# Two transformer layers with gated feed-forward blocks and a multi-branch attention mixer

A Trainium2 kernel in raw Bass, and a series of changes to it. Each change is traced through the code, then its result is given.

Each of two layers runs a gated feed-forward block, a mixer with several attention branches and a second feed-forward block. SP streams weights as numbered slabs into three slots of `raw`; ScalarE rounds each slab into `whi`, VectorE writes the remainder into `wlo`, and TensorE forms the products with these slabs from three matmuls over the two parts. The counters `raw_in`, `hi_done`, `lo_done` and `slab_used` order a slab from load to last use, each wait being computed from the slab number. Activations from `x` are transposed into banks of `ps`, scaled by the norm's gain and split in the same way into `ht_hi` and `ht_lo`, ordered by `xt_ps`, `hth` and `htl`. GpSimd computes the norm factors and part of the gating, and VectorE's mixer steps are counted in `v_step`.

## The inputs

The reference program's inputs, by name, type and shape:

~~~text
x: float32 [1, 256, 1024]
ffn1_norm: float32 [2, 1024]
ffn1_w_gate: float32 [2, 1024, 2816]
ffn1_w_up: float32 [2, 1024, 2816]
ffn1_w_down: float32 [2, 2816, 1024]
mix_norm: float32 [2, 1024]
w_in: float32 [2, 1024, 5852]
cmp_pos_k: float32 [2, 32, 64]
cmp_w1_k: float32 [2, 2048, 128]
cmp_w2_k: float32 [2, 128, 64]
cmp_pos_v: float32 [2, 32, 64]
cmp_w1_v: float32 [2, 2048, 128]
cmp_w2_v: float32 [2, 128, 64]
w_branch_a: float32 [2, 256, 1024]
w_branch_b: float32 [2, 256, 1024]
w_branch_c: float32 [2, 512, 1024]
w_out: float32 [2, 1024, 1024]
ffn2_norm: float32 [2, 1024]
ffn2_w_gate: float32 [2, 1024, 2816]
ffn2_w_up: float32 [2, 1024, 2816]
ffn2_w_down: float32 [2, 2816, 1024]
final_norm: float32 [1024]
~~~

## The kernel

This version passes the check below. Parts that the changes do not touch are left out, as marked.

~~~python
from contextlib import ExitStack
import numpy as np
import concourse.bass as bass
from concourse import mybir
F32 = mybir.dt.float32
F32R = mybir.dt.float32r
BF16 = mybir.dt.bfloat16
ALU = mybir.AluOpType
ACT = mybir.ActivationFunctionType
AX_X = mybir.AxisListType.X
ds = bass.ds
P = 128
SEQ, D, DFF, DEPTH = 256, 1024, 2816, 2
NT = SEQ // P
KD = D // P
HD = 64
EPS = 1e-6
ATT_SCALE = HD ** -0.5
IDX_SCALE = (4 * HD) ** -0.5
TOPK = SEQ // 4
NCMP, CMP_STRIDE, CMP_BLOCK = 15, 16, 32
CPAD = 16
BIG = 1e30
FILL = -3.0e38
TAKEN = -3.4e38
A_Q, A_K, A_V, I_Q, I_K, I_W = 0, 256, 320, 384, 640, 704
B_Q, B_K, B_V, C_Q = 708, 964, 1220, 1476
C_KC, C_VC, C_KS, C_VS, C_KW, C_VW, C_G, M_G = 1988, 2116, 2244, 2372, 2500, 2628, 2756, 2780
NPROJ = M_G
LASTU = NPROJ - 5 * 512
SLAB = 2048
FSTEP = 256
NSTEP = DFF // FSTEP
FFN_SLABS = 3 * NSTEP
MIX_SLABS = 33
LAYER_SLABS = 2 * FFN_SLABS + MIX_SLABS
M_LAST = ((10, 0, 3), (11, 3, 3), (12, 6, 2))
M_BR, M_WO = 25, 29
QBLK = {"A": 0, "I": 2, "B": 4, "R": 6}
KBLK = {"A": 0, "I": 1, "B": 2, "S": 4, "W": 6}
NQB, NKB, NRB = 10, 8, 18
ROPE = {
# ... lines 43 to 49 left out
FILLS = [((0, 1), ("qs", 0), ("qs", 1)), ((2, 3), ("k", 0), ("q", 2)), ((4, 5), ("q", 3), ("k", 1)),
# ... lines 51 to 53 left out
NFILL = len(FILLS) + 2
T1 = 5
SCORE_ORDER = [(1, 0), (0, 1), (3, 0), (2, 1), (1, 1), (0, 0), (3, 1), (2, 0)]
PAIRS = ["I", "C", "B", "S0", "W0", "S1", "W1", "A"]
ENDS = ["B", "W0", "W1", "A"]
SLOTS = [0, 1, 2, 3, 4, 5, 6, None, 7, None]
def pair_at(e):
    return SLOTS[e] if 0 <= e < len(SLOTS) else None
FIRST = [(0, 0, 1), (0, 1, 1), (0, 2, 2), (1, 0, 1), (1, 1, 1), (1, 2, 2), (2, 0, 2), (2, 2, 2)]
PIECE = {p[:2]: n for n, p in enumerate([p for p in FIRST if p[1] + p[2] < 4])}
X_PARTS = ((0, 256), (256, 256), (512, 512))
LAST_ORDER = [0, 2, 1, 3]
V_STEPS = 220
SETUP_WARM, SETUP_G = 1, 18
def build(nc, x_in, ffn1_w_gate, ffn1_w_up, ffn1_w_down, w_in, cmp_w1_k, cmp_w2_k, cmp_w1_v, cmp_w2_v,
# ... lines 69 to 71 left out
    with ctx:
        def sb(name, shape, dt=F32):
            return ctx.enter_context(nc.sbuf_tensor(name, shape, dt))
        def sem(name):
            return ctx.enter_context(nc.semaphore(name))
# ... lines 77 to 143 left out
        ps = ctx.enter_context(nc.psum_tensor("ps", [P, 8, 512], F32))
        def gain(l, n, k):
            c = (n % 3 * DEPTH + l + n // 3) * KD + k
            return cols[:, c:c + 1]
        def pos_c(l, v):
            c = 3 * DEPTH * KD + (v * DEPTH + l) * 16
            return cols[:, c:c + 16]
        def w2k(l):
            return w2_all[:, l, 0:2, :].rearrange("p a b -> p (a b)")
        def w2v(l):
            return w2_all[:, l, 2, :]
        raw_in = [sem(f"raw_in{n}") for n in range(3)]
        hi_done = sem("hi_done")
        lo_done = sem("lo_done")
        slab_used = sem("slab_used")
        waited = sem("waited")
        x_in_sb = [sem(f"x_in{n}") for n in range(3)]
        zeros_in = sem("zeros_in")
        first_in = [sem(f"first_in{n}") for n in range(len(FIRST) - 3)]
        first_hi = sem("first_hi")
        head_ps = sem("head_ps")
        first_lo = sem("first_lo")
        warmed = sem("warmed")
        rows_in = sem("rows_in")
        tables_in = sem("tables_in")
        setup_pe = sem("setup_pe")
        setup_v = sem("setup_v")
        setup_g = sem("setup_g")
        setup_w = sem("setup_w")
        w1_in = [sem(f"w1_in{v}") for v in range(2)]
# ... lines 174 to 208 left out
        last_msq = sem("last_msq")
        last_rstd = sem("last_rstd")
        xg_done = sem("xg_done")
        scaled_out = [sem(f"scaled_out{m}") for m in range(4)]
        at_step = {}
        def ends(l, f):
            return l == DEPTH - 1 and f == 1
        def first_bank(f):
            return 6 if f else 4
        def head_block(l, n, b):
            return l == n == 0 and b < 2
        def turned_x(l, n, k, banks):
            if head_block(l, n, k // 2):
                return ps[:, (2, 3, 6, 1)[k], 0:SEQ]
            return ps[:, banks[(k // 2) % 2], (k % 2) * SEQ:(k % 2 + 1) * SEQ]
        def of(s):
            return s if isinstance(s, tuple) else (0, s)
        def slot(s):
            return of(s)[1] % 3
        def wait_raw(eng, l, s):
            i, c = of(s)
            eng.wait_ge(raw_in[c % 3], l * (32 * LAYER_SLABS // 3) + i * 32 + 32 * (c // 3 + 1))
        def wait_used(eng, l, s):
            i, c = of(s)
            eng.wait_ge(slab_used, l * LAYER_SLABS + i * 3 + (c + 1 + 3))
        def wait_hi(eng, l, s):
            i, c = of(s)
            eng.wait_ge(hi_done, l * LAYER_SLABS + i * 3 + c + 1)
        def wait_lo(eng, l, s):
            i, c = of(s)
            eng.wait_ge(lo_done, l * LAYER_SLABS + i * 3 + c + 1 + 3)
        def piece_cols(p):
            return slice(p[1] * 512, (p[1] + p[2]) * 512)
        def apart(eng):
            eng.sem_inc(waited, 1)
        def wait_step(eng, l, name):
            eng.wait_ge(v_step, l * V_STEPS + at_step[name])
# ... lines 246 to 249 left out
        def score_head(t, h):
            return score_views(t)[:, h // 2, h % 2, :]
        def prob_view(b, t):
            a, w = (0, P) if t == 0 else (512, SEQ)
            return prob[:, b, a:a + 4 * w].rearrange("p (h c) -> p h c", h=4)
# ... lines 255 to 264 left out
        PT_FILLS = [(0, 0), (1, 0), (1, 1)]
        def fills_before(e):
            return 0 if e <= 1 else 1 + 3 * (e - 2)
        def pt_bank(e, f):
            return 6 if f == 1 else 4 if f == 2 and e >= 6 else 5
        PT_LAYER = fills_before(len(PAIRS))
        HID_T, K_OUT, V_OUT = slice(256, 320), slice(320, 352), slice(352, 416)
        def heads_bank(n):
            return 5 if n == 3 else 7
        def heads_parts(n):
            return ((at_hi, at_lo), (bt_hi, bt_lo), (ht_hi[:, 4:6, :], ht_lo[:, 4:6, :]),
                    (ht_hi[:, 6:8, :], ht_lo[:, 6:8, :]))[n]
        def products_to(e):
            return e - 1
        def y_bank(g):
            return (g + 2) % 4
# ... lines 281 to 284 left out
        PT_ACT = 1 + 2 * (len(PAIRS) - 2)
        def acts_before(e):
            return 0 if e <= 1 else 1 + 2 * (e - 2)
# ... lines 288 to 315 left out
        def load_piece(eng, p):
# ... lines 317 to 320 left out
            for j, w in enumerate((ffn1_w_gate, ffn1_w_up)):
                part = w[ds(0, 1), ds(row, nk * P), ds(col, FSTEP)].rearrange("a (k p) c -> p (a k) c", p=P)
                eng.dma_start(v[:, :, j * FSTEP:(j + 1) * FSTEP], part).then_inc(done, 16)
        def table_loads():
            for n, w in enumerate((cmp_w2_k, cmp_w2_k, cmp_w2_v)):
                yield w2_all[:, :, n, :], w.rearrange("l p d -> p l d")
            yield cos_s[:, :, :], cos_t.rearrange("(t p) c -> p t c", p=P)
            yield sin_s[:, :, :], sin_t.rearrange("(t p) c -> p t c", p=P)
        TABLE_DMAS = 5
        def out_part(m):
            half, t = LAST_ORDER[m] // 2, LAST_ORDER[m] % 2
            return out[0, t * P:(t + 1) * P, half * 512:half * 512 + 512]
        block = ctx.enter_context(nc.Block())
        @block.vector
        def _(dve):
            count = [0]
            def step(ins, name=None):
                count[0] += 1
                ins.then_inc(v_step, 1)
                if name is not None:
                    at_step[name] = count[0]
            def own(l):
                dve.wait_ge(v_step, l * V_STEPS + count[0])
            def convert(l, s, w=SLAB):
                wait_raw(dve, l, s)
                wait_hi(dve, l, s)
                i, c = of(s)
                wait_used(dve, l, (i, c - 3))
                n = slot(s)
                nc.vector.tensor_tensor(wlo[:, n, 0:w], raw[:, n, 0:w], whi[:, n, 0:w].bitcast(F32),
                                        ALU.subtract).then_inc(lo_done, 1)
            def convert_piece(p):
                s, c = p[0], piece_cols(p)
                if p[:2] in PIECE:
                    dve.wait_ge(first_in[PIECE[p[:2]]], 32)
                    dve.wait_ge(first_hi, PIECE[p[:2]] + 1)
                else:
                    wait_raw(dve, 0, s)
                    wait_hi(dve, 0, s)
                nc.vector.tensor_tensor(wlo[:, s, c], raw[:, s, c], whi[:, s, c].bitcast(F32), ALU.subtract)\
                    .then_inc(first_lo if p[:2] in PIECE else lo_done, 1)
            def prep(l, n, banks, blocks=range(4)):
                for k in [2 * b + j for b in blocks for j in range(2)]:
                    if head_block(l, n, k // 2):
                        dve.wait_ge(hth, k + 1)
                    elif k % 2 == 0:
                        dve.wait_ge(hth, (l * 3 + n) * KD + k + 2)
                    src = turned_x(l, n, k, banks)
                    nc.vector.scalar_tensor_tensor(ht_lo[:, k, :], src, gain(l, n, k),
                                                   ht_hi[:, k, :].bitcast(F32), ALU.mult,
                                                   ALU.subtract).then_inc(htl, 1)
            def residual(l, n, bank0, factor, last_slab, banks=None):
                for g in range(4):
                    if g == 2 and banks:
                        convert(l, last_slab + 2)
                        prep(l, n + 1, banks, [0])
                    half, t = g // 2, g % 2
# ... lines 378 to 382 left out
                    nc.vector.scalar_tensor_tensor(xv, ps[:, bank0 + g, :], factor, xv, ALU.mult,
                                                   ALU.add).then_inc(x_new, 1)
                if banks:
                    prep(l, n + 1, banks, [1])
            def products(l, f, i):
                r = l * 2 + f
                for t in range(NT):
                    dve.wait_ge(silu_done, r * (2 * NSTEP) + i * 2 + t + 1)
                    if not (isinstance(i, int) and i == 0):
                        dve.wait_ge(at_ps, r * NSTEP + i)
                    bank = t + (first_bank(f) if isinstance(i, int) and i == 0 else 0)
                    nc.vector.scalar_tensor_tensor(act[:, t, :], ps[:, bank, FSTEP:2 * FSTEP], rstd[:, t:t + 1],
                                                   sg[:, t, :], ALU.mult, ALU.mult).then_inc(act_done, 1)
            def act_rest(l, f, i):
                dve.wait_ge(ath, (l * 2 + f) * NSTEP + i + 1)
                hi, lo = act_parts(i)
                nc.vector.tensor_tensor(lo, ps[:, 2, :], hi.bitcast(F32), ALU.subtract).then_inc(atl, 1)
            def ffn(l, f):
                n, s0 = 2 * f, f * (FFN_SLABS + MIX_SLABS)
                if f == l == 0:
                    for m, p in enumerate(FIRST):
                        convert_piece(p)
                        if m in (0, 1, 3, 4):
                            prep(l, n, (2, 3), [m - m // 3])
                    dve.wait_ge(setup_g, SETUP_G)
                else:
                    prep(l, n, (2, 3) if f == 0 else (4, 5), [2, 3])
                    convert(l, s0 + 2)
                dve.wait_ge(rstd_ready, (l * 3 + n) * 3 + 3)
                products(l, f, 0)
                convert(l, s0 + 3)
                act_rest(l, f, 0)
                def one(i, end=False):
                    r, c = (0, 3 * i) if isinstance(i, int) else (i, 0)
                    convert(l, (r, s0 + c + 1))
                    convert(l, (r, s0 + c + 2))
                    products(l, f, i)
                    if isinstance(i, int):
                        act_rest(l, f, i)
                    if not end:
                        convert(l, (r, s0 + c + 3))
                    if not isinstance(i, int):
                        act_rest(l, f, i)
                with dve.Fori(1, NSTEP - 1) as i:
                    one(i)
                one(NSTEP - 1, ends(l, f))
                if not ends(l, f):
                    residual(l, n, 4, 0.5, s0 + FFN_SLABS - 1, (2, 3))
            def rope(l, u):
                if u == 0:
                    dve.wait_ge(tables_in, TABLE_DMAS * 16)
                dve.wait_ge(proj_done, l * 12 + 2 * u + 2)
                for c0, nh, b0, dup in ROPE[u]:
# ... lines 436 to 470 left out
            def hidden_rows(l):
                dve.wait_ge(compressed_ps, l + 1)
                step(nc.vector.tensor_copy(hid_rows, ps[:, 7, 0:P]), ("hidden rows",))
# ... lines 474 to 498 left out
            def maxima(l, e):
                pair, b = PAIRS[e], e % 2
                own(l)
                dve.wait_ge(sc_ps, l * len(PAIRS) + e + 1)
                if pair != "C":
                    for t in range(NT):
# ... lines 505 to 553 left out
            def select_round(l, n):
# ... lines 555 to 563 left out
                if n == 7:
                    own(l)
                    step(nc.vector.tensor_scalar(sel_b[:, :], work[:, :], TAKEN, -BIG, ALU.not_equal, ALU.mult),
                         ("selected",))
            def branch_out(l, br, order, pieces=range(4)):
                for g in pieces:
                    half, t = g // 2, g % 2
                    if g < 3:
                        dve.wait_ge(y_ps, l * 9 + order * 3 + g + 1)
                    else:
                        wait_used(dve, l, FFN_SLABS + (M_BR, M_BR + 2, M_BR + 3)[order])
                    dve.wait_ge(gate_ready, l * 12 + 4 * br + 2 * half + t + 1)
                    gv = gate[:, t, br, half * 512:(half + 1) * 512]
                    bank = (y_bank(g), 4 + g, g)[order]
                    step(nc.vector.tensor_tensor(gv, ps[:, bank, :], gv, ALU.mult), ("gated", br, g))
                    if order == 2:
                        own(l)
                        dve.wait_ge(zsum, l * 4 + g + 1)
                        step(nc.vector.tensor_tensor(gv, gv, gate[:, t, 1, half * 512:(half + 1) * 512],
                                                     ALU.add), ("z", g))
# ... lines 584 to 589 left out
            def mixer(l):
                S = FFN_SLABS
# ... lines 592 to 702 left out
            dve.wait_ge(last_rstd, 1)
            nc.vector.tensor_scalar(xg[:, 0, :], xg[:, 0, :], rstd[:, 0:1], None, ALU.mult).then_inc(scaled_out[0], 1)
            last_residual(3)
            weigh(2)
# ... lines 707 to 711 left out
        def _(pool):
# ... lines 713 to 716 left out
            def own():
                pool.wait_ge(setup_g, n[0])
            step(nc.gpsimd.memset(mhalf[:, :], -0.5))
            assert n[0] == SETUP_WARM
# ... lines 721 to 748 left out
            for part in x_in_sb:
                pool.wait_ge(part, 16)
            pool.sem_inc(x_new, 4)
            def norm(p):
                pool.wait_ge(ssq_done, p * NT + NT)
                apart(pool)
                nc.gpsimd.tensor_scalar(msq[:, :], ssq[:, :], 1.0 / D, EPS, ALU.mult, ALU.add).then_inc(rstd_ready, 1)
                pool.wait_ge(rstd_ready, p * 3 + 1)
                nc.gpsimd.tensor_tensor(rstd[:, :], msq[:, :], mhalf[:, :], ALU.pow).then_inc(rstd_ready, 1)
                pool.wait_ge(rstd_ready, p * 3 + 2)
                apart(pool)
                nc.gpsimd.tensor_scalar(hrstd[:, :], rstd[:, :], 0.5, None, ALU.mult).then_inc(rstd_ready, 1)
            for l in range(DEPTH):
                norm(l * 3)
                norm(l * 3 + 1)
                for w in range(6):
                    for t in range(NT):
                        pool.wait_ge(gate_t, l * 12 + 2 * w + t + 1)
                        apart(pool)
                        gv = gate[:, t, w // 2, (w % 2) * 512:(w % 2 + 1) * 512]
                        nc.gpsimd.tensor_scalar(gv, gv, 0.5, 0.5, ALU.mult, ALU.add).then_inc(gate_ready, 1)
                for g in range(4):
                    half, t = g // 2, g % 2
                    wait_step(pool, l, ("gated", 2, g))
                    a, b = (gate[:, t, br, half * 512:(half + 1) * 512] for br in (1, 2))
                    nc.gpsimd.tensor_tensor(a, a, b, ALU.add).then_inc(zsum, 1)
                norm(l * 3 + 2)
            for t in range(NT):
                pool.wait_ge(last_msq, t + 1)
                nc.gpsimd.tensor_tensor(rstd[:, t:t + 1], msq[:, t:t + 1], mhalf[:, t:t + 1], ALU.pow)\
                    .then_inc(last_rstd, 1)
        @block.scalar
        def _(eng):
            eng.dma_start(rows[:, :], rows_dram).then_inc(rows_in, 16)
            load_x(eng, 1)
            load_piece(eng, FIRST[1])
            def convert(l, s, w=SLAB):
                wait_raw(eng, l, s)
                i, c = of(s)
                wait_used(eng, l, (i, c - 3))
                n = slot(s)
                nc.scalar.activation(whi[:, n, 0:w], raw[:, n, 0:w], ACT.Copy).then_inc(hi_done, 1)
            def convert_piece(p):
                s, c = p[0], piece_cols(p)
                if p[:2] in PIECE:
                    eng.wait_ge(first_in[PIECE[p[:2]]], 32)
                else:
                    wait_raw(eng, 0, s)
                nc.scalar.activation(whi[:, s, c], raw[:, s, c], ACT.Copy)\
                    .then_inc(first_hi if p[:2] in PIECE else hi_done, 1)
            def squares(p):
                for t in range(NT):
                    nc.scalar.activation(p_t[:, t, :].bitcast(BF16), x[:, t, :], ACT.Square,
                                         accum_out=ssq[:, t:t + 1]).then_inc(ssq_done, 1)
            def prep(l, n, banks, blocks=range(4)):
                for k in [2 * b + j for b in blocks for j in range(2)]:
                    if head_block(l, n, k // 2) and k % 2 == 0:
                        eng.wait_ge(head_ps, k // 2 + 1)
                    else:
                        eng.wait_ge(xt_ps, (l * 3 + n) * 4 + k // 2 + 1)
                    src = turned_x(l, n, k, banks)
                    nc.scalar.activation(ht_hi[:, k, :], src, ACT.Copy,
                                         scale=gain(l, n, k)).then_inc(hth, 1)
                if 3 in blocks and not l == n == 0:
                    squares(l * 3 + n)
            def silu(l, f, i, first):
                r, s0 = l * 2 + f, f * (FFN_SLABS + MIX_SLABS)
                wait_used(eng, l, s0 + 1 if first else s0 + 3 * i if isinstance(i, int) else (i, s0))
                for t in range(NT):
                    if not first:
                        eng.wait_ge(act_done, r * (2 * NSTEP) + i * 2 + t - 1)
                    nc.scalar.activation(sg[:, t, :], ps[:, t + (first_bank(f) if first else 0), 0:FSTEP], ACT.Silu,
                                         scale=rstd[:, t:t + 1]).then_inc(silu_done, 1)
            def act_round(l, f, i):
                eng.wait_ge(at_ps, (l * 2 + f) * NSTEP + i + 1)
                nc.scalar.activation(act_parts(i)[0], ps[:, 2, :], ACT.Copy).then_inc(ath, 1)
            def ffn(l, f):
                n, s0 = 2 * f, f * (FFN_SLABS + MIX_SLABS)
                if f == l == 0:
                    for m, p in enumerate(FIRST):
                        convert_piece(p)
                        if m == 0:
                            eng.wait_ge(setup_v, 1)
                        if m in (0, 1, 3, 4):
                            prep(l, n, (2, 3), [m - m // 3])
                        if m == 5:
                            squares(0)
                else:
                    prep(l, n, (2, 3) if f == 0 else (4, 5))
                    convert(l, s0 + 2)
                if f == 1:
                    warm_up()
                eng.wait_ge(rstd_ready, (l * 3 + n) * 3 + 3)
                silu(l, f, 0, True)
                convert(l, s0 + 3)
                act_round(l, f, 0)
                def one(i, end=False):
                    r, c = (0, 3 * i) if isinstance(i, int) else (i, 0)
                    convert(l, (r, s0 + c + 1))
                    convert(l, (r, s0 + c + 2))
                    silu(l, f, i, False)
                    if not end:
                        convert(l, (r, s0 + c + 3))
                    act_round(l, f, i)
                with eng.Fori(1, NSTEP - 1) as i:
                    one(i)
                one(NSTEP - 1, ends(l, f))
                if not ends(l, f):
                    convert(l, s0 + FFN_SLABS + 1)
# ... lines 858 to 863 left out
            def gates(l, w):
                wait_used(eng, l, FFN_SLABS + 14 + 2 * w)
                for t in range(NT):
                    nc.scalar.activation(gate[:, t, w // 2, (w % 2) * 512:(w % 2 + 1) * 512], ps[:, t, :], ACT.Tanh,
                                         scale=hrstd[:, t:t + 1]).then_inc(gate_t, 1)
            def exps(l, e, before=None):
                pair, b = PAIRS[e], e % 2
                if pair == "I":
                    eng.wait_ge(sc_ps, l * len(PAIRS) + e + 1)
                    for t in range(NT):
                        o = prob_view(b, t).rearrange("p (j e) c -> p j e c", e=2)
# ... lines 875 to 894 left out
            def prob_out(l, e, f):
                eng.wait_ge(pt_ps, l * PT_LAYER + fills_before(e) + f + 1)
                if PAIRS[e] == "C":
                    nc.scalar.activation(pc_t, ps[:, pt_bank(e, f), 0:SEQ], ACT.Copy).then_inc(pt_a, 1)
                    return
                if e > 2:
                    eng.wait_ge(o_ps, l * 6 + products_to(e - 1))
                nc.scalar.activation(p_t[:, f, :], ps[:, pt_bank(e, f), :], ACT.Copy).then_inc(pt_a, 1)
            def heads_out(l, n):
                eng.wait_ge(o_ps, l * 6 + products_to(PAIRS.index(ENDS[n])))
                if n >= 2:
                    wait_used(eng, l, FFN_SLABS + 24)
                hi = heads_parts(n)[0]
                nc.scalar.activation(hi[:, :, :].rearrange("p j c -> p (j c)"), ps[:, heads_bank(n), :],
                                     ACT.Copy).then_inc(heads_hi, 1)
            def turned(l, n):
                k, bank = 2 * n, 4 + n
                eng.wait_ge(ot_ps, l * 4 + n + 1)
                nc.scalar.activation(ht_hi[:, k:k + 2, :].rearrange("p k c -> p (k c)"), ps[:, bank, :],
                                     ACT.Copy).then_inc(ot_h, 1)
            def mixer(l):
                S = FFN_SLABS
                prep(l, 1, (2, 3))
                last_width = {S + m: nk * LASTU for m, _, nk in M_LAST}
                for m in range(2, 14):
                    convert(l, S + m, last_width.get(S + m, SLAB))
                    if m == 3:
                        eng.wait_ge(rstd_ready, (l * 3 + 1) * 3 + 3)
                    if m % 2 and m < 12:
                        project_out(l, m // 2 - 1)
                project_out(l, 5)
                for f in range(0, NFILL, 2):
                    if f == T1 + 1:
                        convert(l, S + 14)
                        eng.wait_ge(proj_done, l * 12 + 12)
                        nc.scalar.activation(cgt[:, :, :], pr[:, :, C_G:C_G + 24], ACT.Tanh,
                                             scale=0.5).then_inc(cg_done, 1)
                    eng.wait_ge(fill_ps, l * NFILL + f + 1)
                    copy_fill(lambda o, i, k: copied.append(nc.scalar.activation(o, i, ACT.Copy, scale=k)), f)
                    copied.pop().then_inc(fill_a, 1)
                    copied.clear()
                convert(l, S + 15)
                convert(l, S + 16)
                gates(l, 0)
                exps(l, 0)
                wait_step(eng, l, ("gelu arg",))
                nc.scalar.activation(hid3[:, :], hid2[:, :], ACT.Tanh, scale=0.7978845608028654).then_inc(gelu_t, 1)
                convert(l, S + 17)
                for e in range(len(SLOTS)):
                    k, before = pair_at(e), pair_at(e - 1)
                    if e in (2, 4, 6, 8):
                        gates(l, e // 2)
                    if before:
                        prob_out(l, before, 0)
                    if e == 4:
                        heads_out(l, 0)
                    if e == 6:
                        heads_out(l, 1)
                    if e > 0:
                        convert(l, S + 17 + e)
                    if k:
                        exps(l, k, before)
                    elif before:
                        prob_out(l, before, 2)
                gates(l, 5)
                heads_out(l, 2)
                heads_out(l, 3)
                for m in range(27, 30):
                    convert(l, S + m)
                for n in range(2):
                    turned(l, n)
                convert(l, S + 30)
                for n in range(2, 4):
                    turned(l, n)
                for m in range(31, 35):
                    convert(l, S + m)
            def warm_up():
                nc.scalar.activation(warm[:, :], mhalf[:, 0:1], ACT.Silu).then_inc(warmed, 1)
            copied = []
            eng.wait_ge(setup_g, SETUP_WARM)
            warm_up()
            for l in range(DEPTH):
                ffn(l, 0)
                mixer(l)
# ... lines 979 to 994 left out
        def _(pe):
            def three(o, xh, xl, wh, wl, start, stop):
                nc.tensor.matmul(o, xh, wh, start=start, stop=False)
                nc.tensor.matmul(o, xh, wl, start=False, stop=False)
                return nc.tensor.matmul(o, xl, wh, start=False, stop=stop)
            def ready(l, s):
                wait_hi(pe, l, s)
                wait_lo(pe, l, s)
            def prep(l, n, banks, blocks=range(4)):
                for b in blocks:
                    if l == n == 0:
                        pe.wait_ge(x_in_sb[min(b, 2)], 16)
                    else:
                        pe.wait_ge(x_new, (l * 3 + n) * 4 + 2 * (b // 2) + 2)
                    if b >= 2:
                        pe.wait_ge(htl, (l * 3 + n) * KD + 2 * (b - 1))
                    for j in range(2):
                        for t in range(NT):
                            ins = nc.tensor.transpose(turned_x(l, n, 2 * b + j, banks)[:, t * P:(t + 1) * P],
                                                      x[:, t, (2 * b + j) * P:(2 * b + j + 1) * P], ident[:, :])
                        if j == 0 and head_block(l, n, b):
                            ins.then_inc(head_ps, 1)
                    ins.then_inc(xt_ps, 1)
            def wide(l, s, k0, nk, banks, width, kstart, kstop, first=False, n=0, halfway=None, at=2, pieces=False):
                if not pieces:
                    ready(l, s)
                wv = whi[:, slot(s), 0:nk * width].rearrange("p (k c) -> p k c", k=nk)
                wr = wlo[:, slot(s), 0:nk * width].rearrange("p (k c) -> p k c", k=nk)
                for kk in range(nk):
                    k = k0 + kk
                    if halfway and kk == at:
                        halfway()
                    if pieces and (s, kk) in PIECE:
                        pe.wait_ge(first_hi, PIECE[s, kk] + 1)
                        pe.wait_ge(first_lo, PIECE[s, kk] + 1)
                    elif pieces and kk == 2:
                        ready(l, s)
                    if first:
                        pe.wait_ge(htl, (l * 3 + n) * KD + k + 1)
                    for t in range(NT):
                        ins = three(ps[:, banks[t], 0:width], ht_hi[:, k, t * P:(t + 1) * P],
                                    ht_lo[:, k, t * P:(t + 1) * P], wv[:, kk, :], wr[:, kk, :],
                                    k == kstart, k == kstop)
                ins.then_inc(slab_used, 1)
            def tall(l, s, hi, lo, k0, bank0, start, stop, signal=None, between={}, bank_of=lambda g: g,
                     order=range(4)):
                ready(l, s)
# ... lines 1042 to 1053 left out
                    elif signal is not None:
                        ins.then_inc(signal, 1)
            def gate_up(l, f, i, first=False, halfway=None):
                r, s0 = l * 2 + f, f * (FFN_SLABS + MIX_SLABS)
                if not first:
                    pe.wait_ge(act_done, r * (2 * NSTEP) + i * 2)
                for a in range(2):
                    s = s0 + a if first else s0 + 3 * i - 1 + a if isinstance(i, int) else (i, s0 - 1 + a)
                    b = first_bank(f) if first else 0
                    head = l == f == 0 and first
                    wide(l, s, 4 * a, 4, (b, b + 1), 512, 0, KD - 1, first, 2 * f,
                         halfway if a == 0 else None, 3 if head else 2, head)
            def turn(l, f, i):
                r = l * 2 + f
                pe.wait_ge(act_done, r * (2 * NSTEP) + i * 2 + 2)
                for j in range(2):
                    for t in range(NT):
                        ins = nc.tensor.transpose(ps[:, 2, j * SEQ + t * P:j * SEQ + (t + 1) * P],
                                                  act[:, t, j * P:(j + 1) * P], ident[:, :])
                ins.then_inc(at_ps, 1)
            def down(l, f, i, s, start=False, between={}, order=range(4)):
                pe.wait_ge(atl, (l * 2 + f) * NSTEP + i + 1)
                if isinstance(i, int) and i == NSTEP - 1:
                    tall(l, s, ht_hi, ht_lo, KD - 2, 4, False, True, sub_out, between, order=order)
                else:
                    tall(l, s, at_hi, at_lo, 0, 4, start, False, None, between)
            def ffn(l, f):
                s0, last = f * (FFN_SLABS + MIX_SLABS), NSTEP - 1
                banks = (2, 3) if f == 0 else (4, 5)
                if f == l == 0:
                    prep(l, 0, banks, [0, 1])
                gate_up(l, f, 0, True, lambda: prep(l, 2 * f, banks, [2, 3]))
                wide(l, s0 + 2, 0, 4, (0, 1), 512, 0, KD - 1, pieces=l == f == 0)
                turn(l, f, 0)
                wide(l, s0 + 3, 4, 4, (0, 1), 512, 0, KD - 1)
                down(l, f, 0, s0 + 4, start=True)
                turn(l, f, 1)
                with pe.Fori(2, last) as i:
                    gate_up(l, f, i)
                    down(l, f, i - 1, (i, s0 + 1))
                    turn(l, f, i)
                gate_up(l, f, last)
                down(l, f, last - 1, s0 + 3 * last + 1, between={2: lambda: turn(l, f, last)})
                if not ends(l, f):
                    n = 2 * f + 1
                    down(l, f, last, s0 + FFN_SLABS - 1, between={3: lambda: prep(l, n, (2, 3), [0])})
                    prep(l, n, (2, 3), [1])
                else:
                    down(l, f, last, s0 + FFN_SLABS - 1, order=LAST_ORDER)
            def fill(l, f):
                bank = 4 + f % 4
                if f >= 4:
                    if f % 2:
                        wait_step(pe, l, ("fill", f - 4))
                    else:
                        pe.wait_ge(fill_a, l * 7 + (f - 4) // 2 + 1)
                for j in range(2):
                    for t in range(NT):
                        cols_out = slice(j * SEQ + t * P, j * SEQ + (t + 1) * P)
                        if f < len(FILLS):
                            b = FILLS[f][0][j]
                            src = rs[:, t, b, :] if b < NRB else \
                                pr[:, t, C_Q + (b - NRB) * P:C_Q + (b - NRB + 1) * P]
                            ins = nc.tensor.transpose(ps[:, bank, cols_out], src, ident[:, :])
                        else:
                            c0 = (C_KC if f == len(FILLS) else C_VC) + j * HD
# ... lines 1120 to 1194 left out
            def weighted(l, e):
# ... lines 1196 to 1219 left out
                ins.then_inc(o_ps, 1)
            def turn_z(l, *pieces):
                for n in pieces:
                    wait_step(pe, l, ("z", 1 if n < 2 else 3))
# ... lines 1224 to 1229 left out
            def mixer(l):
                S = FFN_SLABS
# ... lines 1232 to 1254 left out
                def turn_hidden():
                    wait_step(pe, l, ("hidden rows",))
                    apart(pe)
                    nc.tensor.matmul(ps[:, 7, HID_T], hid_rows, fold[:, :], start=True, stop=True).then_inc(cmp_ps, 1)
                def compressed():
                    wait_step(pe, l, ("hidden",))
                    nc.tensor.matmul(ps[:, 7, K_OUT], w2k(l), hid[:, 0:32], start=True, stop=True).then_inc(cmp_ps, 1)
                    nc.tensor.matmul(ps[:, 7, V_OUT], hid_v[:, :, :].rearrange("p h c -> p (h c)"), w2v(l), start=True,
                                     stop=True).then_inc(cmp_ps, 1)
# ... lines 1264 to 1289 left out
                tall(l, S + 27, ht_hi, ht_lo, 4, 4, False, True, y_ps)
                wait_step(pe, l, ("gated", 1, 3))
                tall(l, S + 28, ht_hi, ht_lo, 6, 0, True, True, y_ps, {3: lambda: turn_z(l, 0, 1)})
                for a in range(4):
# ... lines 1294 to 1296 left out
                    if a == 0:
                        tall(l, S + 29, ht_hi, ht_lo, 0, 0, True, False, None,
                             {3: lambda: wait_step(pe, l, ("gated", 0, 3))})
                    elif a < 3:
                        tall(l, S + 29 + a, ht_hi, ht_lo, 2 * a, 0, False, False)
# ... lines 1302 to 1313 left out
            pe.wait_ge(setup_g, 5)
            nc.tensor.transpose(ps[:, 0, 0:112], rows[:, :], ident[0:112, 0:112]).then_inc(setup_pe, 1)
            idle_matmuls(2)
            for l in range(DEPTH):
# ... lines 1318 to 1321 left out
        def _(sp):
            def load(l, s, parts):
                i, c = of(s)
                before = c - 3
                sp.wait_ge(lo_done, l * LAYER_SLABS + i * 3 + before + 1 + 3)
                for dst, src in parts:
                    sp.dma_start(dst, src).then_inc(raw_in[slot(s)], 16)
            def rows_cols(w, l, r0, nk, c0, n):
                v = w[ds(l, 1), ds(r0, nk * P), ds(c0, n)]
                return v.rearrange("a (k p) c -> p (a k) c", p=P)
            def slab(s, nk):
                return lambda w: raw[:, slot(s), 0:nk * w].rearrange("p (k c) -> p k c", k=nk)
            def load_gate_up(l, s, wg, wu, a, col):
                v = slab(s, 4)(512)
                load(l, s, [(v[:, :, 0:FSTEP], rows_cols(wg, l, 512 * a, 4, col, FSTEP)),
                            (v[:, :, FSTEP:], rows_cols(wu, l, 512 * a, 4, col, FSTEP))])
            def load_first():
                load_x(sp, 0)
                for p in FIRST:
                    if p == (1, 0, 1):
                        load_x(sp, 2)
                    if p != FIRST[1]:
                        load_piece(sp, p)
            def load_halves(l, s, w, r0, nk, c0, n):
                v = slab(s, nk)(n)
                h = nk // 2
                load(l, s, [(v[:, 0:h, :], rows_cols(w, l, r0, h, c0, n)),
                            (v[:, h:nk, :], rows_cols(w, l, r0 + h * P, nk - h, c0, n))])
            def ffn(l, f, wg, wu, wd):
                s0 = f * (FFN_SLABS + MIX_SLABS)
                i0 = 1
                if l == f == 0:
                    load_first()
                    load_gate_up(l, s0 + 3, wg, wu, 1, FSTEP)
                    load_halves(l, s0 + 4, wd, 0, 2, 0, D)
                    i0 = 2
                else:
                    for a in range(2):
                        load_gate_up(l, s0 + a, wg, wu, a, 0)
                with sp.Fori(i0, NSTEP) as i:
                    for a in range(2):
                        load_gate_up(l, (i, s0 - 1 + a), wg, wu, a, i * FSTEP)
                    load_halves(l, (i, s0 + 1), wd, i * FSTEP - FSTEP, 2, 0, D)
                if l == f == 0:
                    for dst, src in table_loads():
                        sp.dma_start(dst, src).then_inc(tables_in, 16)
                load_halves(l, s0 + FFN_SLABS - 1, wd, DFF - FSTEP, 2, 0, D)
                if ends(l, f):
                    sp.wait_ge(x_new, (l * 3 + 2) * 4 + 4)
                    sp.dma_start(gr[:, 0:D], final_norm.rearrange("(a d) -> a d", a=1).broadcast_to([P, D]))\
                        .then_inc(setup_w, 16)
            def mixer(l):
                S = FFN_SLABS
                for m in range(10):
                    load_halves(l, S + m, w_in, 512 * (m % 2), 4, 512 * (m // 2), 512)
                sp.wait_ge(ssq_done, (l * 3 + 1) * NT + NT)
                sp.wait_ge(slab_used, l * LAYER_SLABS + FFN_SLABS + 3)
                for v, a, w in ((0, 0, cmp_w1_k), (1, 0, cmp_w1_v), (1, 1, cmp_w1_v)):
                    sp.dma_start(w1[v][a], rows_cols(w, l, 8 * a * P, 8, 0, P)).then_inc(w1_in[v], 16)
                for m, k0, nk in M_LAST:
                    load_halves(l, S + m, w_in, k0 * P, nk, 5 * 512, LASTU)
                for m in (13, 14):
                    load_halves(l, S + m, w_in, 512 * (m - 13), 4, M_G, 512)
                for q in range(2, 12):
                    if q == 5:
                        sp.wait_ge(fill_ps, (l + 1) * NFILL)
                        sp.dma_start(w1[0][1], rows_cols(cmp_w1_k, l, 8 * P, 8, 0, P)).then_inc(w1_in[0], 16)
                    load_halves(l, S + 13 + q, w_in, 512 * (q % 2), 4, M_G + 512 * (q // 2), 512)
                for m, w, r0 in ((25, w_branch_b, 0), (26, w_branch_c, 0), (27, w_branch_c, 256),
                                 (28, w_branch_a, 0), (29, w_out, 0), (30, w_out, 256), (31, w_out, 512),
                                 (32, w_out, 768)):
                    load_halves(l, S + m, w, r0, 2, 0, D)
            for l in range(DEPTH):
                ffn(l, 0, ffn1_w_gate, ffn1_w_up, ffn1_w_down)
                mixer(l)
                ffn(l, 1, ffn2_w_gate, ffn2_w_up, ffn2_w_down)
            for m in (0, 1, 3):
                sp.wait_ge(scaled_out[m], 1)
                sp.dma_start(out_part(m), xg[:, m, :]).then_inc(out_done, 16)
            sp.wait_ge(out_done, 4 * 16)
_INS = ["x", "ffn1_w_gate", "ffn1_w_up", "ffn1_w_down", "w_in", "cmp_w1_k", "cmp_w2_k", "cmp_w1_v", "cmp_w2_v",
        "w_branch_a", "w_branch_b", "w_branch_c", "w_out", "ffn2_w_gate", "ffn2_w_up", "ffn2_w_down", "final_norm"]
_ROWS = ["ffn1_norm", "mix_norm", "ffn2_norm", "cmp_pos_k", "cmp_pos_v"]
def rope_tables():
    half = HD // 2
    inv = np.float32(10000.0) ** (-np.arange(half, dtype=np.float32) / np.float32(half))
# ... lines 1408 to 1410 left out
def kernel(**inputs):
# ... lines 1412 to 1418 left out
    for name, a in given:
        arrays[f"in_{name}_dram"] = a
        args.append(nc.dram_tensor(f"in_{name}_dram", a.shape, mybir.dt.from_np(a.dtype), kind="ExternalInput").ap())
    args.append(nc.dram_tensor("out_0_dram", (1, SEQ, D), F32, kind="ExternalOutput").ap())
# ... lines 1423 to 1426 left out
~~~

## The check

Each version is built for the chip and then run in the instruction-level simulator with its race detector on. The run must end, and the outputs must be finite and agree with the reference within bounds. A version can fail by a data race (a PSUM bank conflict among them), a semaphore race, a deadlock, NaN or inf, wrong values, a read of memory that it has not written, or a refusal by the build. The simulator fills memory that was never written with NaN and refuses most reads of bytes that still belong to an earlier tile.

## Change 1, to the kernel above

~~~diff
--- before.py
+++ after.py
@@ -963,10 +963,10 @@
                     convert(l, S + m)
                 for n in range(2):
                     turned(l, n)
-                convert(l, S + 30)
+                convert(l, S + 31)
                 for n in range(2, 4):
                     turned(l, n)
-                for m in range(31, 35):
+                for m in range(32, 35):
                     convert(l, S + m)
             def warm_up():
                 nc.scalar.activation(warm[:, :], mhalf[:, 0:1], ACT.Silu).then_inc(warmed, 1)
@@ -1107,7 +1107,7 @@
                         wait_step(pe, l, ("fill", f - 4))
                     else:
                         pe.wait_ge(fill_a, l * 7 + (f - 4) // 2 + 1)
-                for j in range(2):
+                for j in range(2 if f < len(FILLS) else 1):
                     for t in range(NT):
                         cols_out = slice(j * SEQ + t * P, j * SEQ + (t + 1) * P)
                         if f < len(FILLS):
~~~

ScalarE's conversion calls around `turned` in `mixer` now name slabs `S + 31` to `S + 34` rather than `S + 30` to `S + 34`, and `fill` transposes only `j = 0` once `f >= len(FILLS)`. Two things are to be checked: whether `whi` and `hi_done` match each slab that `wait_hi` names, and whether those fills write every PSUM column that `copy_fill` reads.

In layer 0, `S` is 33, so `S + 30` is slab 63. Each ScalarE `convert` adds one to `hi_done`, and `wait_hi` for slab c asks for c + 1. With slab 63 skipped, `whi` slot 0 keeps slab 60, slab 64 supplies count 64, and after `S + 34` the count is 67, one short.

VectorE's `residual` runs `convert(l, last_slab + 2)` ahead of `prep(l, n + 1, banks, [0])`. For the mixer's last slab, 65, that is slab 67, which asks for 68. ScalarE's 68th increment is `convert(l, s0 + 2)` in `ffn(0, 1)`, behind its `prep`, which needs `xt_ps` 11 for block 2. TensorE issues block 2 in `halfway` at `kk == 2` of slab 66, but at `kk == 0` it waits for `htl` 17, which VectorE's block 0 supplies. The circle is closed.

The fills with `f >= len(FILLS)` now write columns 0 to 255 of bank `4 + f % 4`; columns 256 to 511 keep what fill `f - 4` left. That is wrong data, seen only by comparing outputs, and the run stops first.

Verdict: it deadlocks.

Result: the version deadlocked.

~~~text
DeadlockException: Deadlock detected!
simulate(): machine quiescent with 37 timeline(s) still parked — deadlock:
  core 0 I-1826: parked on SemWait { wait: SyncWait { sync_type: semaphore, id: 133, ant_name: Some("ssq_done"), wait_mode: sem_ge_imm, wait_value: Some(6), wait_reg: None }, receive_overhead_ns: 8 }
  core 0 I-2319: parked on SemWait { wait: SyncWait { sync_type: semaphore, id: 130, ant_name: Some("xt_ps"), wait_mode: sem_ge_imm, wait_value: Some(11), wait_reg: None }, receive_overhead_ns: 8 }
  core 0 I-2321: parked on DeviceAcquire { device: Engine { engine: Activation, component: WAIT_STAGE }, role: OTHER, parts: DeviceParts { mask: 65535, mode: 0 } }
  core 0 I-2323: parked on DeviceAcquire { device: Engine { engine: Activation, component: WAIT_STAGE }, role: OTHER, parts: DeviceParts { mask: 65535, mode: 0 } }
[cut]
~~~

## Change 2, to the kernel above

~~~diff
--- before.py
+++ after.py
@@ -161,7 +161,6 @@
         zeros_in = sem("zeros_in")
         first_in = [sem(f"first_in{n}") for n in range(len(FIRST) - 3)]
         first_hi = sem("first_hi")
-        head_ps = sem("head_ps")
         first_lo = sem("first_lo")
         warmed = sem("warmed")
         rows_in = sem("rows_in")
@@ -215,12 +214,6 @@
             return l == DEPTH - 1 and f == 1
         def first_bank(f):
             return 6 if f else 4
-        def head_block(l, n, b):
-            return l == n == 0 and b < 2
-        def turned_x(l, n, k, banks):
-            if head_block(l, n, k // 2):
-                return ps[:, (2, 3, 6, 1)[k], 0:SEQ]
-            return ps[:, banks[(k // 2) % 2], (k % 2) * SEQ:(k % 2 + 1) * SEQ]
         def of(s):
             return s if isinstance(s, tuple) else (0, s)
         def slot(s):
@@ -361,11 +354,8 @@
                     .then_inc(first_lo if p[:2] in PIECE else lo_done, 1)
             def prep(l, n, banks, blocks=range(4)):
                 for k in [2 * b + j for b in blocks for j in range(2)]:
-                    if head_block(l, n, k // 2):
-                        dve.wait_ge(hth, k + 1)
-                    elif k % 2 == 0:
-                        dve.wait_ge(hth, (l * 3 + n) * KD + k + 2)
-                    src = turned_x(l, n, k, banks)
+                    dve.wait_ge(hth, (l * 3 + n) * KD + k + 1)
+                    src = ps[:, banks[(k // 2) % 2], (k % 2) * SEQ:(k % 2 + 1) * SEQ]
                     nc.vector.scalar_tensor_tensor(ht_lo[:, k, :], src, gain(l, n, k),
                                                    ht_hi[:, k, :].bitcast(F32), ALU.mult,
                                                    ALU.subtract).then_inc(htl, 1)
@@ -802,11 +792,8 @@
                                          accum_out=ssq[:, t:t + 1]).then_inc(ssq_done, 1)
             def prep(l, n, banks, blocks=range(4)):
                 for k in [2 * b + j for b in blocks for j in range(2)]:
-                    if head_block(l, n, k // 2) and k % 2 == 0:
-                        eng.wait_ge(head_ps, k // 2 + 1)
-                    else:
-                        eng.wait_ge(xt_ps, (l * 3 + n) * 4 + k // 2 + 1)
-                    src = turned_x(l, n, k, banks)
+                    eng.wait_ge(xt_ps, (l * 3 + n) * 4 + k // 2 + 1)
+                    src = ps[:, banks[(k // 2) % 2], (k % 2) * SEQ:(k % 2 + 1) * SEQ]
                     nc.scalar.activation(ht_hi[:, k, :], src, ACT.Copy,
                                          scale=gain(l, n, k)).then_inc(hth, 1)
                 if 3 in blocks and not l == n == 0:
@@ -1010,10 +997,8 @@
                         pe.wait_ge(htl, (l * 3 + n) * KD + 2 * (b - 1))
                     for j in range(2):
                         for t in range(NT):
-                            ins = nc.tensor.transpose(turned_x(l, n, 2 * b + j, banks)[:, t * P:(t + 1) * P],
+                            ins = nc.tensor.transpose(ps[:, banks[b % 2], j * SEQ + t * P:j * SEQ + (t + 1) * P],
                                                       x[:, t, (2 * b + j) * P:(2 * b + j + 1) * P], ident[:, :])
-                        if j == 0 and head_block(l, n, b):
-                            ins.then_inc(head_ps, 1)
                     ins.then_inc(xt_ps, 1)
             def wide(l, s, k0, nk, banks, width, kstart, kstop, first=False, n=0, halfway=None, at=2, pieces=False):
                 if not pieces:
~~~

The first norm's early blocks lose their own PSUM banks and `head_ps`, and VectorE's `prep` now waits for `hth` at `k + 1` for every `k`. Two things are to be checked: whether ScalarE and VectorE accesses to one bank of `ps` stay ordered as the chip requires, and whether transposes into a reused bank wait, through `htl`, for all its earlier readers.

At `l == n == 0`, block 0's transposes now put k = 0 in columns 0 to 255 and k = 1 in columns 256 to 511 of bank 2, then raise `xt_ps` to 1. ScalarE waits for that same count for both k, so after its k = 0 read raises `hth` to 1 it goes straight on to read k = 1. VectorE waits for `hth` 1 and reads k = 0. Only VectorE's own k = 1 waits for `hth` 2, so nothing separates ScalarE's second read from VectorE's first. The page "PSUM — Partial Sum Buffer" of the Trainium skill states that two engines on one bank and quadrant at once collide, reads of disjoint columns included. Both reads span 128 partitions.

Block 2 returns to bank 2 and waits for `htl` 2; block 3 returns to bank 3 and waits for `htl` 4. VectorE raises `htl` for each k only after `hth` reached `k + 1`, so these counts cover both engines' earlier reads. Reuse is ordered; the unordered reads of bank 2 are a race that a chip also suffers.

Verdict: it fails with a data race.

Result: the version failed with a data race.

~~~text
PsumBankConflict: PSUM bank conflict (core 0): DVE READ(ps) and the earlier Activation READ(ps) both use PSUM bank 2, partitions 0-31, and nothing orders them: the earlier instruction is Activation instruction #8 and engine DVE is only synchronized with Activation instructions through #7. Two engines may not access one 2048-byte PSUM bank within the same 32-partition quadrant at the same time, reads included and whether or not their bytes overlap (here partitions 0-127 on Activation and 0-127 on DVE): the bank is one single-ported RAM per partition and the hardware does not arbitrate. On trn2 the NEFF runs to completion and NRT reports TRAINIUM_NC_ERROR_TYPE_PSUM_COLLISION (NRT_EXEC_COMPLETED_WITH_ERR, code 1004), a colliding read can return corrupted data and a colliding Activation or DVE write is mostly dropped; measured for every pairing of a PE write, an Activation read or write and a DVE read or write in one block, clean across quadrants and across banks. Order the two with a semaphore wait, or put them on different banks. (neuron-cc's scheduler fences such pairs, in a pass concourse does not run; Tile serializes the accesses to each PSUM bank.)
[cut]
~~~

## Change 3, to the kernel above

~~~diff
--- before.py
+++ after.py
@@ -1024,11 +1024,6 @@
                     k = k0 + kk
                     if halfway and kk == at:
                         halfway()
-                    if pieces and (s, kk) in PIECE:
-                        pe.wait_ge(first_hi, PIECE[s, kk] + 1)
-                        pe.wait_ge(first_lo, PIECE[s, kk] + 1)
-                    elif pieces and kk == 2:
-                        ready(l, s)
                     if first:
                         pe.wait_ge(htl, (l * 3 + n) * KD + k + 1)
                     for t in range(NT):
@@ -1060,9 +1055,8 @@
                 for a in range(2):
                     s = s0 + a if first else s0 + 3 * i - 1 + a if isinstance(i, int) else (i, s0 - 1 + a)
                     b = first_bank(f) if first else 0
-                    head = l == f == 0 and first
                     wide(l, s, 4 * a, 4, (b, b + 1), 512, 0, KD - 1, first, 2 * f,
-                         halfway if a == 0 else None, 3 if head else 2, head)
+                         halfway if a == 0 else None)
             def turn(l, f, i):
                 r = l * 2 + f
                 pe.wait_ge(act_done, r * (2 * NSTEP) + i * 2 + 2)
@@ -1083,7 +1077,7 @@
                 if f == l == 0:
                     prep(l, 0, banks, [0, 1])
                 gate_up(l, f, 0, True, lambda: prep(l, 2 * f, banks, [2, 3]))
-                wide(l, s0 + 2, 0, 4, (0, 1), 512, 0, KD - 1, pieces=l == f == 0)
+                wide(l, s0 + 2, 0, 4, (0, 1), 512, 0, KD - 1)
                 turn(l, f, 0)
                 wide(l, s0 + 3, 4, 4, (0, 1), 512, 0, KD - 1)
                 down(l, f, 0, s0 + 4, start=True)
~~~

TensorE's `wide` now waits with `ready` for each whole opening slab instead of piece by piece, and the opening `halfway` call moves from `kk == 3` to `kk == 2`. Two things are to be checked: whether ScalarE and VectorE can finish slab 0 without the transposes that `halfway` issues, and whether `hi_done` and `lo_done` cover every piece of `whi` and `wlo`.

ScalarE's opening loop converts `FIRST[0]`, preps block 0, converts `FIRST[1]`, preps block 1, and at m = 2 converts `(0, 2, 2)`, which ends slab 0. VectorE's loop has the same order. Blocks 0 and 1 are transposed by `prep(l, 0, banks, [0, 1])` ahead of `gate_up`; blocks 2 and 3 are first needed at m = 3 and 4. So `ready` for slab 0 is met without `halfway`. At `kk == 2`, `halfway` waits for `htl` 2 and 4, reached by m = 1, before rewriting banks 2 and 3, whose readers k = 0 and 1 those counts cover. The sums lie in banks 4 and 5. Slabs 1 and 2 end at m = 5 and 7, after those transposes.

The pieces of each slab add up to 2048 columns. Only the last is outside `PIECE`, so `hi_done` reaches 1, 2, 3 and `lo_done` 4, 5, 6, as `ready` asks. The page "PSUM — Partial Sum Buffer" of the Trainium skill calls both engines' queues strict FIFO with increments fired on completion, so each last piece's count covers the earlier ones.

Verdict: it passes the check.

Result: the version passed the check.
